# A change to a kernel

A Trainium2 kernel in Tile. Each change is traced through the code before it is run; then its result is given, and at the end why.

## The inputs

From the reference program:

~~~python
D_MODEL = 1024
BATCH = 1
SEQ = 256
DEPTH = 2
N_MIXERS = 2
RET_HEADS = 4
RET_QK_DIM = D_MODEL // RET_HEADS
RET_V_DIM = 2 * RET_QK_DIM
RET_CHUNK = 128
RET_IN_DIM = 2 * RET_HEADS * RET_QK_DIM + 2 * RET_HEADS * RET_V_DIM
NSA_HEADS = 16
NSA_GROUPS = 4
NSA_HPG = NSA_HEADS // NSA_GROUPS
NSA_HEAD_DIM = D_MODEL // NSA_HEADS
NSA_KV_DIM = NSA_GROUPS * NSA_HEAD_DIM
NSA_IN_DIM = D_MODEL + 6 * NSA_KV_DIM + 3 * NSA_HEADS
CMP_BLOCK = 32
CMP_STRIDE = 16
CMP_HIDDEN = 256
SEL_BLOCK = 64
SEL_TOP = 16
WINDOW = 512
Q_BLOCK = 128
FORCED_SCORE = 1e4
INVALID_SCORE = -1.0
D_FF = 2816
FFN_RES = 0.5
DN_ALPHA = (2 * DEPTH) ** 0.25
DN_BETA = (8 * DEPTH) ** -0.25
LN_EPS = 1e-5
GN_EPS = 1e-6
NEG_INF = -1e30
ADA_GAIN = 0.1
N_RET_LAYERS = (DEPTH + 1) // 2
N_NSA_LAYERS = DEPTH // 2
kernel_name = 'hybrid_retention_nsa_macaron_deepnorm'
_drawn_inputs = setup_inputs
def setup_inputs(seed: int = 0) -> dict:
    key = jax.random.key(seed)
    ks = jax.random.split(key, 20)
    def w(k, shape, fan_in, gain=1.0):
        return jax.random.normal(k, shape, jnp.float32) * (gain * fan_in ** -0.5)
    D = D_MODEL
    dh = NSA_HEAD_DIM
    return {
        'x': jax.random.normal(ks[0], (BATCH, SEQ, D), jnp.float32),
        'c': jax.random.normal(ks[1], (BATCH, D), jnp.float32),
        'ada_w': w(ks[2], (DEPTH, D, 9 * D), D, ADA_GAIN),
        'ada_b': 0.01 * jax.random.normal(ks[3], (DEPTH, 9 * D), jnp.float32),
        'ln_g': 1.0 + 0.02 * jax.random.normal(ks[4], (DEPTH, 3, D), jnp.float32),
        'ln_b': 0.02 * jax.random.normal(ks[5], (DEPTH, 3, D), jnp.float32),
        'ffn_w_in': w(ks[6], (DEPTH, 2, D, 2 * D_FF), D),
        'ffn_w_out': w(ks[7], (DEPTH, 2, D_FF, D), D_FF, DN_BETA),
        'ret_w_in': w(ks[8], (N_RET_LAYERS, D, RET_IN_DIM), D),
        'ret_w_out': w(ks[9], (N_RET_LAYERS, RET_HEADS * RET_V_DIM, D), RET_HEADS * RET_V_DIM, DN_BETA),
        'nsa_w_in': w(ks[10], (N_NSA_LAYERS, D, NSA_IN_DIM), D),
        'nsa_w_out': w(ks[11], (N_NSA_LAYERS, D, D), D, DN_BETA),
        'nsa_pe_k': 0.1 * jax.random.normal(ks[12], (N_NSA_LAYERS, CMP_BLOCK, dh), jnp.float32),
        'nsa_pe_v': 0.1 * jax.random.normal(ks[13], (N_NSA_LAYERS, CMP_BLOCK, dh), jnp.float32),
        'nsa_ck_w1': w(ks[14], (N_NSA_LAYERS, CMP_BLOCK * dh, CMP_HIDDEN), CMP_BLOCK * dh),
        'nsa_ck_w2': w(ks[15], (N_NSA_LAYERS, CMP_HIDDEN, dh), CMP_HIDDEN),
        'nsa_cv_w1': w(ks[16], (N_NSA_LAYERS, CMP_BLOCK * dh, CMP_HIDDEN), CMP_BLOCK * dh),
        'nsa_cv_w2': w(ks[17], (N_NSA_LAYERS, CMP_HIDDEN, dh), CMP_HIDDEN),
    }
def setup_inputs(seed=0):
    import zlib
    import numpy as np
    out = dict(_drawn_inputs(seed))
    spreads = {}
    factors = {'ada_b': 6.242, 'nsa_pe_k': 8.0, 'nsa_pe_v': 5.138, 'nsa_ck_w1': 3.168, 'nsa_ck_w2': 3.226}
    for name, (base, spread) in spreads.items():
        noise = np.random.default_rng([zlib.crc32(name.encode()), seed]).standard_normal(out[name].shape)
        drawn = base * np.exp(spread * noise) if base else spread * noise
        out[name] = jnp.asarray(drawn.astype(out[name].dtype))
    for name, factor in factors.items():
        out[name] = (out[name] * factor).astype(out[name].dtype)
    return out
~~~

## The kernel

This version passes the check below. Parts that the changes do not touch are left out, as marked.

~~~python
from contextlib import ExitStack
import numpy as np
import concourse.bass as bass
import concourse.tile as tile
from concourse import mybir
from concourse._compat import with_exitstack
F32 = mybir.dt.float32
F32R = mybir.dt.float32r
AF = mybir.ActivationFunctionType
ALU = mybir.AluOpType
AX = mybir.AxisListType
PSUM = bass.MemoryType.PSUM
DRAM = bass.MemoryType.DRAM
P = 128
D = 1024
KT = D // P
SEQ = 256
DFF = 2816
NF = DFF // P
CH = 2048
RH, RQK, RV = 4, 256, 512
NH, NG, DH = 16, 4, 64
HPG = NH // NG
NCMP, CMPB = 15, 32
HID = 256
NEG = -1e30
FAR = 1e33
ALPHA = float((2 * 2) ** 0.25)
# ... lines 29 to 32 left out
AHEAD = 2
FAR_AHEAD = 3
VCOLS = 1536
def stream_plan():
    plan = []
    def ffn(l, f):
        first = l == 0 and f == 0
        done = 0
        for i in range(NF):
            if not (first and i < NHEAD):
                plan.append(("in", l, f, i))
            elif i < KT:
                plan.append(("in0", l, f, i))
            while done < NF // 2 - TAIL and 2 * done + 3 <= i and not (first and i < NHEAD):
                plan.append(("out", l, f, done))
                done += 1
        plan.extend(("out", l, f, j) for j in range(done, NF // 2))
    ffn(0, 0)
    plan += [("rv", 0, 0), ("rv", 0, 1), ("rg", 0, 0), ("rg", 0, 1), ("rq", 0), ("rk", 0), ("rq", 1), ("rk", 1)]
    for h in range(1, RH):
        if h > 1:
            plan += [("rq", h), ("rk", h)]
        plan += [("rv", h, 0), ("rv", h, 1), ("rg", h, 0), ("rg", h, 1), ("ro", 2 * h - 2), ("ro", 2 * h - 1)]
# ... lines 56 to 63 stand in the diff
PLAN = stream_plan()
WHERE = {c: n for n, c in enumerate(PLAN)}
@with_exitstack
def tile_model(ctx, tc, io):
    nc = tc.nc
    V, A, G, T = nc.vector, nc.scalar, nc.gpsimd, nc.tensor
    const = ctx.enter_context(tc.tile_pool(name="const", bufs=1))
    wpool = ctx.enter_context(tc.tile_pool(name="wpool", bufs=2))
    work = ctx.enter_context(tc.tile_pool(name="work", bufs=2))
    psm = ctx.enter_context(tc.tile_pool(name="psm", bufs=4, space=PSUM))
    psy = ctx.enter_context(tc.tile_pool(name="psy", bufs=4, space=PSUM))
    dram = ctx.enter_context(tc.tile_pool(name="dram", bufs=1, space=DRAM))
    def bank(name, pool=None):
        pool = pool or psm
        return pool.tile([P, 512], F32, name=name, tag="y" if pool is psy else "m")
    def t4(name, shape=(P, D), dtype=F32):
        return work.tile(list(shape), dtype, name=name, tag="t4", bufs=7)
    def row_of(src, offset, name):
        r = t4(name)
        nc.sync.dma_start(r, bass.AP(tensor=src.tensor, offset=src.offset + offset, ap=[[0, P], [1, D]]))
        return r
    adab = const.tile([P, 2, 72], F32, name="adab")
    A.dma_start(adab, io["ada_b"])
    mhalf = const.tile([P, 1], F32, name="mhalf")
    G.memset(mhalf, -0.5)
    warm = const.tile([P, 1], F32, name="warm")
    A.activation(warm, mhalf, AF.Silu)
    cb = const.tile([P, D], F32, name="cb")
    nc.sync.dma_start(cb, bass.AP(tensor=io["c"].tensor, offset=io["c"].offset, ap=[[0, P], [1, D]]))
    A.activation(cb, cb, AF.Silu)
# ... lines 94 to 97 left out
    x_dram = [dram.tile([P, 2, D], F32, name=f"x_dram{s}") for s in range(5)]
    r_dram = [dram.tile([3 * KT, P], F32, name=f"r_dram{s}") for s in range(6)]
    def rstd_of(var, eps, name):
        r = work.tile([P, 1], F32, name=name, tag="rstd", bufs=4)
        G.tensor_scalar(r, var, eps, 1.0, op0=ALU.add, op1=ALU.mult)
        G.tensor_tensor(r, r, mhalf, op=ALU.pow)
# ... lines 104 to 110 left out
    ada_at, ada_tiles = [0], []
    def ada_fetch():
        l, m, k = ada_order[ada_at[0]]
        ada_at[0] += 1
        w = wpool.tile([P, D], F32, name="ada_w", tag="ada", bufs=3)
        nc.sync.dma_start(w, io["ada_w"][l, m, k])
        ada_tiles.append((l, m, k, w))
    def ada_run():
        l, m, k, w = ada_tiles.pop(0)
        u = m * KT + k
        V.scalar_tensor_tensor(w, w, 1.0, cb, op0=ALU.mult, op1=ALU.mult, accum_out=mod[:, l, u:u + 1])
# ... lines 122 to 127 left out
    ada_plan = [0, 0, 0, 0]
    def tick(at):
        n0, u0, n1, u1 = ada_plan
        while ada_tiles:
            ada_run()
        if n0 <= at < n1:
            upto = u0 - (u0 - u1) * (at - n0 + 1) // (n1 - n0)
            while ada_at[0] < min(upto, len(ada_order)):
# ... lines 136 to 143 left out
    def to_rows(s, first, n):
        def run():
            ps = bank(f"psr{s}_{first}")
            T.transpose(ps[:n * KT, :P], cols[:, s, first:first + n].rearrange("p a b -> p (a b)"), ident)
            r = work.tile([2 * KT, P], F32, name="rows", tag="rows", bufs=2)
            A.activation(r[:n * KT], ps[:n * KT, :P], AF.Copy)
            later.append([1, lambda: nc.sync.dma_start(r_dram[s][first * KT:(first + n) * KT], r[:n * KT])])
# ... lines 151 to 174 left out
        G.tensor_scalar(g, g, 1.0, rw, op0=ALU.add, op1=ALU.mult)
# ... lines 176 to 181 left out
            raws[n] = wpool.tile([P, CH], F32, name="raw", tag="raw", bufs=3)
            nc.sync.dma_start(raws[n], io["w"][n])
            fetched[0] += 1
    def prefetch(upto, vcols=VCOLS):
        while split[0] <= min(upto, len(PLAN) - 1):
            n = split[0]
            fetch(n)
            raw = raws.pop(n)
            hi = wpool.tile([P, CH], F32R, name="wh", tag="wh", bufs=5)
            lo = wpool.tile([P, CH], F32R, name="wl", tag="wl", bufs=5)
            for a in range(0, CH, CH if n else CH // 2):
                cs = slice(a, a + (CH if n else CH // 2))
                A.activation(hi[:, cs], raw[:, cs], AF.Copy)
            for e, a, b in ((V, 0, vcols), (G, vcols, CH)):
                e.tensor_tensor(lo[:, a:b], raw[:, a:b], hi[:, a:b].bitcast(F32), op=ALU.subtract)
            chunks[n] = (hi, lo)
            split[0] += 1
    def get(key, n=SEQ, ahead=AHEAD, vcols=VCOLS, far=FAR_AHEAD):
        at = WHERE[key]
        prefetch(at + ahead, vcols)
        tick(at)
        if far:
            fetch(split[0] - 1 + far)
        return [x.rearrange("p (k n) -> p k n", n=n) for x in chunks.pop(at)]
# ... lines 206 to 219 left out
    def out_side(y, t, half, w, j, f, first, last):
        (hi, lo), (fh, fl) = w, f
        cs = slice(half * 512, half * 512 + 512)
# ... lines 223 to 227 left out
        G.tensor_scalar(hi, x, 1.0, 0.0, op0=ALU.mult, op1=ALU.add)
        G.tensor_tensor(lo, x, hi.bitcast(F32), op=ALU.subtract)
    def split_psum(hi, lo, ps):
        A.activation(hi, ps, AF.Copy)
        return V.tensor_tensor(lo, ps, hi.bitcast(F32), op=ALU.subtract)
    class Parts:
        def __init__(self, total):
            self.tiles, self.total = {}, total
        def pair(self, j):
            if j not in self.tiles:
                self.tiles[j] = (work.tile([P, 2, SEQ], F32R, name="fh", tag="fh", bufs=5),
                                 work.tile([P, 2, SEQ], F32R, name="fl", tag="fl", bufs=5))
            return self.tiles[j]
        def at(self, i):
            h, l = self.pair(i // 2)
            return h[:, i % 2], l[:, i % 2]
    def banks_y(s):
        return [[bank(f"y{s}_{t}_{h}", psy) for h in range(2)] for t in range(2)]
    def outs(ys, parts, w, i):
        for t in range(2):
            for j in range(2):
                for h in range(2):
                    out_side(ys[t], t, h, w, j, parts.at(i + j), i + j == 0, False)
    def tail(ys, parts, ws, t, mid=None):
# ... lines 252 to 262 left out
    class Norm:
# ... lines 264 to 277 left out
        def half(self, t, h, y):
# ... lines 279 to 282 left out
            cs = slice(h * 512, h * 512 + 512)
# ... lines 284 to 286 left out
        def end(self, t):
# ... lines 288 to 292 left out
            for h in range(2):
                cs = slice(h * 512, h * 512 + 512)
# ... lines 295 to 297 left out
        def turn(self, t, hT, pool=None):
            for q in range(2):
                ps = bank(f"pst{self.s}_{t}_{q}", pool)
                for j in range(4):
                    k = 4 * q + j
                    T.transpose(ps[:, j * P:(j + 1) * P], self.u[t][:, k * P:(k + 1) * P], ident)
                hh, hl = [x[:, 4 * q:4 * q + 4, t * P:(t + 1) * P] for x in hT]
                last = split_psum(hh, hl, ps.rearrange("p (a b) -> p a b", a=4))
            return last
        def post(self, now):
            self.ln = self.ln_rows()
            def run(t):
                x, mv, r = self.x[t], self.mv[t], self.r[t]
                nm = work.tile([P, 1], F32, name="nm", tag="nm", bufs=2)
                G.tensor_scalar(nm, mv[:, 0:1], r, -1.0, op0=ALU.mult, op1=ALU.mult)
                G.tensor_scalar(x, x, r, nm, op0=ALU.mult, op1=ALU.add)
                G.tensor_tensor(x, x, self.ln[0], op=ALU.mult)
                G.tensor_tensor(x, x, self.ln[1], op=ALU.add)
                store = lambda: nc.sync.dma_start(x_dram[self.s][:, t, :], x)
                if now:
                    store()
                else:
                    later.append([2, store])
# ... lines 321 to 325 left out
    class Ffn:
# ... lines 327 to 331 left out
        def enter(self, ctx, hT):
            self.hT = hT
            self.pool = ctx.enter_context(tc.tile_pool(name=f"ffn{self.s}", bufs=2, reuse_waits="tile"))
# ... lines 335 to 342 left out
        def head(self, t, mid=None):
# ... lines 344 to 356 left out
            def turn():
                pt = bank(f"pat{self.s}_{t}")
                for i, sa in enumerate(sas):
                    T.transpose(pt[:, i * P:(i + 1) * P], sa, ident)
                ptv = pt.rearrange("p (a b) -> p a b", b=P)
                for i in range(0, HEAD, 2):
                    n = min(2, HEAD - i)
                    split_psum(*[x[:, :n, t * P:(t + 1) * P] for x in self.parts.pair(i // 2)], ptv[:, i:i + n])
# ... lines 365 to 384 left out
        def tail(self, t, mid=None):
# ... lines 386 to 388 left out
    def start(ffn):
        hh, hl = ffn.hT
        pss = [bank(f"p0_{i}", psm if i < 4 else psy) for i in range(NHEAD)]
        for k in range(KT):
# ... lines 393 to 403 left out
            for a, hs in ((hi, (hh, hl)), (lo, (hh,))):
                for i in range(NHEAD):
                    for u in range(2):
                        ps = pss[i][:, u * SEQ:(u + 1) * SEQ]
                        cs = slice(i * SEQ + u * P, i * SEQ + u * P + P)
# ... lines 409 to 415 left out
    class Retention:
# ... lines 417 to 419 left out
        def enter(self, ctx, hT):
            self.hT = hT
            self.pool = ctx.enter_context(tc.tile_pool(name="ret", bufs=1, reuse_waits="tile"))
# ... lines 423 to 425 left out
        def head(self, t, mid=None):
# ... lines 427 to 464 left out
        def scores(self, h, q, k):
            (qh, ql), (kh, kl) = q, k
            ps = bank(f"ps{h}")
            for j in range(2):
                o = ps[:, 0:SEQ] if j == 0 else ps[:, SEQ:SEQ + P]
                js, qs = slice(j * P, (j + 1) * P), slice(j * P, SEQ)
                for d in range(2):
                    T.matmul(o, kh[:, d, js], qh[:, d, qs], start=d == 0, stop=False)
                    T.matmul(o, kh[:, d, js], ql[:, d, qs], start=False, stop=False)
                    T.matmul(o, kl[:, d, js], qh[:, d, qs], start=False, stop=d == 1)
            s32 = self.pool.tile([P, 384], F32, name="s32", tag="s32")
            sh = self.pool.tile([P, 384], F32R, name="sh", tag="sh")
            sl = self.pool.tile([P, 384], F32R, name="sl", tag="sl")
            V.tensor_tensor(s32[:, :SEQ], ps[:, :SEQ], self.dec[:, h], op=ALU.mult)
            V.tensor_tensor(s32[:, SEQ:], ps[:, SEQ:384], self.dec[:, h, :P], op=ALU.mult)
            A.activation(sh, s32, AF.Copy)
            V.tensor_tensor(sl, s32, sh.bitcast(F32), op=ALU.subtract)
            return sh, sl
        def heads_out(self, h, s, v, sg):
            (vh, vl), turns = v, []
            for t in range(2):
                po = bank(f"po{h}_{t}")
# ... lines 487 to 499 left out
                def turn(t=t, on=on):
                    pt = bank(f"pto{h}_{t}")
                    for j in range(4):
                        T.transpose(pt[:, j * P:(j + 1) * P], on[:, j * P:(j + 1) * P], ident)
                    ptv = pt.rearrange("p (c a b) -> p c a b", c=2, a=2)
                    for c in range(2):
                        fh, fl = [x[:, :, t * P:(t + 1) * P] for x in self.parts.pair(2 * h + c)]
                        split_psum(fh, fl, ptv[:, c])
                turns.append(turn)
            return turns
        def body(self, first, ada):
            nc.sync.dma_start(self.dec, io["decay"])
            ada_plan[:] = [WHERE[("rg", 0, 1)], ada_at[0], WHERE[("rk", 3)], ada]
            w = get(("rg", 0, 1), 512)
            for t in range(2):
                self.rows("rg", 0, 1, self.pg, t, w)
            v = self.values(0, self.pv)
            sg = self.silu(0, self.pg)
            q, k = self.cols("rq", 0), self.cols("rk", 0)
            q1 = self.cols("rq", 1)
            s = self.scores(0, q, k)
            k1 = self.cols("rk", 1)
            turns = self.heads_out(0, s, v, sg)
            q, k = q1, k1
            for h in range(1, RH):
# ... lines 525 to 529 left out
                s = self.scores(h, q, k)
                sg = self.silu(h, self.full("rg", h))
                turns = self.heads_out(h, s, v, sg)
                if h == RH - 1:
                    self.norm = Norm(self.s)
                    self.norm.load_ab()
                if h == 1:
                    self.ys = banks_y(self.s)
                for c in (2 * h - 2, 2 * h - 1):
                    if c < 8 - TAIL:
                        outs(self.ys, self.parts, get(("ro", c), D), 2 * c)
            for f in turns:
                f()
        def tail(self, t, mid=None):
            if t == 0:
                self.wt = [get(("ro", j), D, 0) for j in range(8 - TAIL, 8)]
            tail(self.ys, self.parts, self.wt, t, mid)
    class Sparse:
        def __init__(self, s):
            self.s = s
            self.parts = Parts(8)
        def enter(self, ctx, hT):
            self.hT = hT
            pool = self.pool = ctx.enter_context(tc.tile_pool(name="nsa", bufs=1, reuse_waits="tile"))
            self.c = {}
            for name, shape in (("dist", [P, 2, P]), ("slope", [P, NH]), ("cbias", [P, 2, NH, 16]),
                                ("cmask", [P, 2, 16]), ("pe", [P, 2, 16]), ("w2", [P, 2, 2, DH])):
# ... lines 557 to 559 left out
            gw = t4("gw", (P, KT, 48))
            nc.sync.dma_start(gw, io["gate_w"])
            A.activation(gh, gw, AF.Copy)
            G.tensor_tensor(gl, gw, gh.bitcast(F32), op=ALU.subtract)
        def head(self, t, mid=None):
            if t == 0:
                self.w = [get(("nv", 0), 512, 0), get(("nv", 1), 512, 0), get(("nkc",), ahead=0)]
                self.vals = self.pool.tile([P, 2, 512], F32, name="vals")
                self.kc = self.pool.tile([P, 2, SEQ], F32, name="kc", tag="pT", bufs=3)
            p = bank(f"pnv{t}")
            for c in range(2):
                a_side(p, self.w[c], range(4 * c, 4 * c + 4), t, self.hT)
            A.activation(self.vals[:, t], p, AF.Copy)
            if mid is not None:
                mid()
            p = bank(f"pnkc{t}")
            a_side(p[:, :SEQ], self.w[2], range(KT), t, self.hT)
            A.activation(self.kc[:, t], p[:, :SEQ], AF.Copy)
        def pair(self, key, off=0):
            w = get(key)
            p = bank("p" + "".join(map(str, key)))
            for m in range(2):
                b_side(p[:, m * SEQ:(m + 1) * SEQ], w, m * P, P, self.hT)
            return p
        def gates(self):
# ... lines 585 to 591 stand in the diff
                    T.transpose(p[:, t * 48:(t + 1) * 48], ge[:, t * P:(t + 1) * P], ident[:48, :48])
                self.gt = self.pool.tile([P, 2, 48], F32, name="gt")
                V.tensor_scalar(self.gt, p[:, :96].rearrange("p (a b) -> p a b", a=2), 1.0, None, op0=ALU.add)
                V.reciprocal(self.gt, self.gt)
# ... lines 596 to 602 stand in the diff
                    i = pv[gp * 64:gp * 64 + 64, :, par:SEQ]
                    if par:
# ... lines 605 to 611 stand in the diff
                src = bass.AP(tensor=src.tensor, offset=src.offset, ap=[list(src.ap[0]), [2, 16], [16, NCMP]])
                V.tensor_tensor(bt[:, :, g * NCMP:(g + 1) * NCMP], src,
                                self.c["pe"][:, n, :, None].to_broadcast([P, 16, NCMP]), op=ALU.add)
            A.activation(bh, bt, AF.Copy)
            V.tensor_tensor(bl, bt, bh.bitcast(F32), op=ALU.subtract)
            return bh, bl
        def hidden(self, n, wk, b):
            bh, bl = b
            ph = bank(f"ph{n}")
            o = ph[:60, :HID]
            for c in range(2):
                wh, wl = get((wk, c), HID)
                for k in range(8):
                    kk = 8 * c + k
# ... lines 626 to 646 stand in the diff
            p = bank("pkcmp")
            for m in range(2):
                T.matmul(p[:64, :60], self.c["w2"][:, 0, m], ht[:, m], start=m == 0, stop=m == 1)
            pv = p[:64, :60].rearrange("p (g n) -> p g n", g=NG)
            self.kc12 = kc = [self.pool.tile([P, NG, 16], F32R, name=f"kc{x}") for x in (1, 2)]
            for x in kc:
                G.tensor_scalar(x, ident[:, :NG * 16].rearrange("p (g n) -> p g n", g=NG), 0.0, 0.0, op0=ALU.mult, op1=ALU.add)
            for hf in range(2):
                split_psum(*[x[hf * 64:hf * 64 + 64, :, :NCMP] for x in kc], pv)
        def vals_cmp(self, ht):
            p = bank("pvcmp")
            for g in range(NG):
                for m in range(2):
                    T.matmul(p[:NCMP, g * DH:(g + 1) * DH], ht[:, m, g * NCMP:(g + 1) * NCMP],
                             self.c["w2"][:, 1, m], start=m == 0, stop=m == 1)
            self.vc = self.pool.tile([NCMP, NG, DH], F32, name="vc")
            V.tensor_copy(self.vc, p[:NCMP, :NG * DH].rearrange("p (g n) -> p g n", g=NG))
        def keys(self, p):
            k12 = [self.pool.tile([P, 2, 2, SEQ], F32R, name=f"k{x}", tag=f"k{x}") for x in (1, 2)]
            for br in range(2):
                src = p[br * 64:br * 64 + 64].rearrange("p (g n) -> p g n", g=2)
                split_psum(*[x[0:64, :, br] for x in k12], src)
            for x, e in zip(k12, (A, G)):
                i, o = x[0:64].rearrange("p g b n -> p (g b n)"), x[64:128].rearrange("p g b n -> p (g b n)")
                if e is A:
                    A.activation(o, i.bitcast(F32), AF.Copy)
                else:
                    G.tensor_scalar(o, i.bitcast(F32), 1.0, 0.0, op0=ALU.mult, op1=ALU.add)
# ... lines 675 to 681 stand in the diff
                A.activation(qs[0:64, par::2], src, AF.Copy, scale=DH ** -0.5)
                V.scalar_tensor_tensor(qs[64:128, par::2], src, DH ** -0.5, qs[0:64, par::2].bitcast(F32),
                                       op0=ALU.mult, op1=ALU.subtract)
            return qs
        def group(self, g, qs, k):
            w = lambda name, shape, bufs=2: self.pool.tile(shape, F32, name=name, tag=name, bufs=bufs)
            return dict(g=g, qs=qs, k=k, e=[None, None, None],
                        sums=w("sums", [P, 2, 2, 2, 2]), nmax=w("nmax", [P, 2, 2, 2, 2]),
                        ec=w("ec", [P, 2, HPG, 16]), cm=w("cm", [P, 2, HPG]), cs=w("cs", [P, 2, HPG]))
        def scores(self, a, pr):
            g, e = a["g"], a["e"]
            k1, k2 = [x[:, g % 2] for x in a["k"]]
            dist = self.c["dist"]
            if pr == 0:
                e[0] = t4(f"e{g}_0", (P, HPG, 2, P))
            e[1 + pr] = t4(f"e{g}_{1 + pr}", (P, 2, 2, SEQ))
            for hd in (2 * pr, 2 * pr + 1):
                sl = self.c["slope"][:, g * HPG + hd:g * HPG + hd + 1]
                q = [a["qs"][:, hd, t * P:(t + 1) * P] for t in range(2)]
# ... lines 701 to 709 stand in the diff
                                       x[:, :SEQ].rearrange("p (b n) -> p b n", b=2), op0=ALU.mult, op1=ALU.add)
# ... lines 711 to 759 stand in the diff
                    if todo[n] is None:
                        T.transpose(o[:16], ec[:, t, hd], ident)
                    elif t == 0:
                        T.transpose(o, e[0][:, hd, todo[n][0]], ident)
                    else:
                        br, j = todo[n]
                        T.transpose(o, e[1 + hd // 2][:, hd % 2, br, j * P:(j + 1) * P], ident)
                pT = self.pool.tile([P, 512], F32, name="pT", tag="pT", bufs=3)
                if todo[n] is None:
                    A.activation(pT[:16], pt[:16], AF.Copy)
                    ready.append((self.vc[:, g], pT[:NCMP]))
                else:
# ... lines 772 to 840 stand in the diff
                self.wt = [get(("no", j), D, 0) for j in range(4 - TAIL, 4)]
# ... lines 842 to 848 stand in the diff
    stages[0].enter(inner, h)
    start(stages[0])
    for s, part in enumerate(stages):
        part.body(NHEAD if s == 0 else HEAD, ada_by[s])
        norm = part.norm
        if s == 5:
            for t in range(2):
                part.tail(t, lambda: norm.half(t, 0, part.ys[t]))
                norm.half(t, 1, part.ys[t])
                norm.end(t)
# ... lines 859 to 872 stand in the diff
        inner = ExitStack()
        nxt.enter(inner, h)
        prefetch(at + 3)
        nxt.head(0, lambda: norm.turn(1, h, psy))
        prefetch(at + 4)
        nxt.head(1)
        norm.post(s == 3)
    inner.close()
def blocks(w):
    return w.reshape(-1, P, w.shape[1]).transpose(1, 0, 2)
def chunk(inp, key):
    kind = key[0]
    cat = np.concatenate
    if kind in ("in", "in0", "out"):
        _, l, f, i = key
        if kind == "out":
            return blocks(inp["ffn_w_out"][l, f][2 * i * P:(2 * i + 2) * P])
        w = inp["ffn_w_in"][l, f]
        if kind == "in":
            return blocks(cat([w[:, i * P:(i + 1) * P], w[:, DFF + i * P:DFF + (i + 1) * P]], 1))
        r = w[i * P:(i + 1) * P]
        n = NHEAD * P
        return np.stack([r[:, :n].reshape(P, NHEAD, P), r[:, DFF:DFF + n].reshape(P, NHEAD, P)], 2)
# ... lines 896 to 905 left out
    if kind in ("ck", "cv"):
        return blocks(inp[f"nsa_{kind}_w1"][0][key[1] * 1024:(key[1] + 1) * 1024])
    if kind == "no":
        return blocks(inp["nsa_w_out"][0][2 * key[1] * P:(2 * key[1] + 2) * P])
    w = inp["nsa_w_in"][0]
    kv = [w[:, D + 256 * j:D + 256 * (j + 1)] for j in range(6)]
    if kind == "nkc":
        return blocks(kv[0])
    if kind == "nvc":
        return blocks(kv[1])
    if kind == "nv":
        return blocks(cat([kv[3], kv[5]], 1)[key[1] * 512:(key[1] + 1) * 512])
    if kind == "nq":
# ... lines 919 to 921 left out
def constants():
    f = np.float32
    i = np.arange(P)
    lg = np.log(f(1.0) - np.exp2(f(-5.0) - np.arange(RH, dtype=f)))
    d = np.arange(SEQ)[None, :] - i[:, None]
    decay = np.where(d[:, None, :] >= 0, np.exp(lg[None, :, None] * np.maximum(d, 0)[:, None, :].astype(f)), 0.0)
    decay = (decay * RQK ** -0.5).astype(f)
    far = (P + i[:, None] - i[None, :]).astype(f)
    near = np.where(i[:, None] >= i[None, :], i[:, None] - i[None, :], FAR).astype(f)
    slopes = np.exp2(f(-8.0) * np.arange(1, NH + 1, dtype=f) / f(NH)).astype(f)
    end = np.arange(16) * 16 + CMPB - 1
    t = i[:, None] + P * np.arange(2)[None, :]
    dc = t[:, :, None] - end
    ok = (dc >= 0) & (np.arange(16) < NCMP)
    cbias = np.where(ok[:, :, None, :], -slopes[:, None] * dc[:, :, None, :].astype(f), f(NEG)).astype(f)
    return {
        "ident": np.eye(P, dtype=f),
        "decay": np.ascontiguousarray(decay),
        "dist": np.ascontiguousarray(np.stack([far, near], 1)),
        "slope": np.ascontiguousarray(np.broadcast_to(-slopes, (P, NH))),
        "cbias": np.ascontiguousarray(cbias),
        "cmask": np.ascontiguousarray(ok.astype(f)),
    }
def layout(inp):
    c = np.ascontiguousarray
    x = inp["x"][0]
    out = {
        "x": c(x.reshape(2, P, D).transpose(1, 0, 2)),
        "xT": c(x.T.reshape(KT, P, SEQ).transpose(1, 0, 2)),
        "c": c(inp["c"][0]),
        "ada_w": c(inp["ada_w"].transpose(0, 2, 1).reshape(2, 9, KT, P, D)),
        "ada_b": c(inp["ada_b"].reshape(2, 72, P).transpose(2, 0, 1)),
        "ln_cols": c(np.stack([inp["ln_g"], inp["ln_b"]]).reshape(2, 6, KT, P).transpose(3, 0, 1, 2)),
        "ln_rows": c(np.stack([inp["ln_g"], inp["ln_b"]]).reshape(2, 6, D)),
        "gate_w": c(blocks(inp["nsa_w_in"][0][:, D + 6 * 256:])),
        "pe": c(np.stack([inp["nsa_pe_k"][0], inp["nsa_pe_v"][0]]).reshape(2, 16, P).transpose(2, 0, 1)),
        "w2": c(np.stack([inp["nsa_ck_w2"][0], inp["nsa_cv_w2"][0]]).reshape(2, 2, P, DH).transpose(2, 0, 1, 3)),
    }
    w = np.empty((len(PLAN), P, CH), np.float32)
    for n, key in enumerate(PLAN):
        w[n] = chunk(inp, key).reshape(P, CH)
    out["w"] = w
    out.update(constants())
    return out
def kernel(**inputs):
    import concourse.bacc as bacc
    from concourse.bass_utils import run_bass_kernel_spmd
    arrays = layout({k: np.asarray(v) for k, v in inputs.items()})
    nc = bacc.Bacc("TRN2", target_bir_lowering=False, num_devices=1, dynamic_dma_scratch_size=1024)
    io = {k: nc.dram_tensor(f"in_{k}", a.shape, mybir.dt.from_np(a.dtype), kind="ExternalInput").ap()
# ... lines 972 to 978 stand in the diff
~~~

## The check

Each version is built for the chip and then run in the instruction-level simulator with its race detector on. The run must end, and the outputs must be finite and agree with the reference within bounds. A version can fail by a data race, a semaphore race, a deadlock, NaN or inf, wrong values, a read of memory that it has not written, or a refusal by the build. The simulator fills memory that was never written with NaN and refuses most reads of bytes that still belong to an earlier tile. Tile gives a tile its slot at its first write; tiles of one tag take their slots in the order in which the code first writes them, while other ready work may be reordered; a deadlock over slots is found when the kernel is built.

## Change 1, to the kernel above

~~~diff
--- before.py
+++ after.py
@@ -56,8 +56,8 @@
     plan += [("ro", 6), ("ro", 7)]
     ffn(0, 1)
     ffn(1, 0)
-    plan += [("nv", 0), ("nv", 1), ("nkc",), ("nvc",), ("nk", 0), ("ck", 0), ("ck", 1), ("nq", 0)]
-    plan += [("cv", 0), ("cv", 1), ("nq", 1), ("nk", 1), ("nq", 2), ("nq", 3)]
+    plan += [("nv", 0), ("nv", 1), ("nkc",), ("nvc",), ("nk", 0), ("nq", 0), ("nq", 1)]
+    plan += [("ck", 0), ("ck", 1), ("cv", 0), ("cv", 1), ("nk", 1), ("nq", 2), ("nq", 3)]
     plan += [("no", j) for j in range(4)]
     ffn(1, 1)
     return plan
@@ -585,7 +585,8 @@
             p = bank("pgate")
             b_side(p[:48, :SEQ], self.gw, 0, 48, self.hT)
             ge = self.pool.tile([48, SEQ], F32, name="ge", tag="ge")
-            A.activation(ge, p[:48, :SEQ], AF.Exp, scale=-1.0)
+            V.tensor_scalar(ge, p[:48, :SEQ], -1.0, 80.0, op0=ALU.mult, op1=ALU.min)
+            A.activation(ge, ge, AF.Exp)
             def turn():
                 p = bank("pgt")
                 for t in range(2):
@@ -596,7 +597,7 @@
             return turn
         def windows(self, n, p):
             pv = p.rearrange("p (m n) -> p m n", m=2)
-            tt = t4(f"tt{n}", (P, NG, SEQ))
+            tt = wpool.tile([P, NG, SEQ], F32, name=f"tt{n}", tag="ada", bufs=3)
             for gp in range(2):
                 for par in range(2):
                     o = tt[par * 64:par * 64 + 64, gp::2, 0:SEQ - par]
@@ -605,7 +606,7 @@
                         A.activation(o, i, AF.Copy)
                     else:
                         V.tensor_copy(o, i)
-            bt = t4(f"bt{n}", (P, 16, NG * NCMP))
+            bt = wpool.tile([P, 16, NG * NCMP], F32, name=f"bt{n}", tag="ada", bufs=3)
             bh, bl = [t4(f"b{n}{x}", (P, 16, NG * NCMP), F32R) for x in range(2)]
             for g in range(NG):
                 src = tt[:, g, :]
@@ -626,21 +627,24 @@
                     T.matmul(o, bh[:, kk], wh[:, k], start=kk == 0, stop=False)
                     T.matmul(o, bh[:, kk], wl[:, k], start=False, stop=False)
                     T.matmul(o, bl[:, kk], wh[:, k], start=False, stop=kk == 15)
-            hx = self.pool.tile([60, HID], F32, name="hx", tag="hx")
-            hu = self.pool.tile([60, HID], F32, name="hu", tag="hu")
+            hx = self.pool.tile([60, HID], F32, name="hx", tag="hx", bufs=2)
+            c0 = float(np.sqrt(2.0 / np.pi))
             V.tensor_copy(hx, o)
+            hu = self.pool.tile([60, HID], F32, name="hu", tag="hu", bufs=2)
             G.tensor_tensor(hu, hx, hx, op=ALU.mult)
-            c0 = float(np.sqrt(2.0 / np.pi))
             G.tensor_scalar(hu, hu, 0.044715 * c0, c0, op0=ALU.mult, op1=ALU.add)
             G.tensor_tensor(hu, hu, hx, op=ALU.mult)
-            A.activation(hu, hu, AF.Tanh)
-            V.scalar_tensor_tensor(hx, hu, 1.0, hx, op0=ALU.add, op1=ALU.mult)
+            V.tensor_scalar(hu, hu, -2.0, 80.0, op0=ALU.mult, op1=ALU.min)
+            A.activation(hu, hu, AF.Exp)
+            V.tensor_scalar(hu, hu, 1.0, None, op0=ALU.add)
+            V.reciprocal(hu, hu)
+            V.tensor_tensor(hx, hu, hx, op=ALU.mult)
             def turn():
                 p = bank(f"pht{n}")
                 for m in range(2):
                     T.transpose(p[:, m * 60:(m + 1) * 60], hx[:, m * P:(m + 1) * P], ident[:60, :60])
                 ht = self.pool.tile([P, 2, 60], F32, name="ht", tag=f"ht{n}")
-                A.activation(ht, p[:, :120].rearrange("p (a b) -> p a b", a=2), AF.Copy, scale=0.5)
+                A.activation(ht, p[:, :120].rearrange("p (a b) -> p a b", a=2), AF.Copy)
                 return ht
             return turn
         def keys_cmp(self, ht):
@@ -675,7 +679,7 @@
             return k12
         def queries(self, g):
             p = self.pair(("nq", g))
-            qs = t4(f"qs{g}", (P, HPG, SEQ), F32R)
+            qs = wpool.tile([P, HPG, SEQ], F32R, name=f"qs{g}", tag="ada", bufs=3)
             qv = p.rearrange("p (m n) -> p m n", m=2)
             for par in range(2):
                 src = qv[par * 64:par * 64 + 64]
@@ -701,9 +705,6 @@
                 x, y = bank(f"px{g}_{hd}", psy), bank(f"py{g}_{hd}", psy)
                 for n, kk in enumerate((k1, k2)):
                     T.matmul(x[:, :SEQ], q[0], kk[:, :, :P], start=n == 0, stop=n == 1)
-                for t in range(2):
-                    for n in range(2):
-                        T.matmul(x[:, SEQ + 16 * t:SEQ + 16 * t + 16], q[t], self.kc12[n][:, g], start=n == 0, stop=n == 1)
                 for n, kk in enumerate((k1, k2)):
                     T.matmul(y, q[1], kk.rearrange("p b n -> p (b n)"), start=n == 0, stop=n == 1)
                 V.scalar_tensor_tensor(e[0][:, hd], dist[:, 1:2, :].to_broadcast([P, 2, P]), sl,
@@ -711,49 +712,57 @@
                 V.scalar_tensor_tensor(e[1 + pr][:, hd % 2], dist.rearrange("p j n -> p (j n)")[:, None, :]
                                        .to_broadcast([P, 2, SEQ]), sl,
                                        y.rearrange("p (b n) -> p b n", b=2), op0=ALU.mult, op1=ALU.add)
-                V.tensor_tensor(a["ec"][:, :, hd], x[:, SEQ:SEQ + 32].rearrange("p (t n) -> p t n", t=2),
-                                self.c["cbias"][:, :, g * HPG + hd], op=ALU.add)
             hs = slice(2 * pr, 2 * pr + 2)
             V.tensor_reduce(a["nmax"][:, pr, 0], e[0][:, hs], axis=AX.X, op=ALU.max, negate=True)
             V.tensor_reduce(a["nmax"][:, pr, 1], e[1 + pr], axis=AX.X, op=ALU.max, negate=True)
-            if pr == 1:
-                ec, cm = a["ec"], a["cm"]
-                V.tensor_reduce(cm, ec, axis=AX.X, op=ALU.max)
-                ev = ec.rearrange("p a b c -> p (a b) c")
-                G.tensor_tensor(ev, ev, cm.rearrange("p a b -> p (a b)")[:, :, None].to_broadcast([P, 8, 16]),
-                                op=ALU.subtract)
+        def scores_cmp(self, a):
+            g, ec, cm = a["g"], a["ec"], a["cm"]
+            x = bank(f"pxc{g}")
+            for hd in range(HPG):
+                for t in range(2):
+                    o = x[:, (t * HPG + hd) * 16:(t * HPG + hd + 1) * 16]
+                    for n in range(2):
+                        T.matmul(o, a["qs"][:, hd, t * P:(t + 1) * P], self.kc12[n][:, g], start=n == 0, stop=n == 1)
+            V.tensor_tensor(ec, x[:, :P].rearrange("p (t h n) -> p t h n", t=2, h=HPG),
+                            self.c["cbias"][:, :, g * HPG:(g + 1) * HPG], op=ALU.add)
+            V.tensor_reduce(cm, ec, axis=AX.X, op=ALU.max)
+            ev = ec.rearrange("p a b c -> p (a b) c")
+            G.tensor_tensor(ev, ev, cm.rearrange("p a b -> p (a b)")[:, :, None].to_broadcast([P, 8, 16]),
+                            op=ALU.subtract)
+        def gates_of(self, g):
+            return self.gt[:, :, g * 12:(g + 1) * 12].rearrange("p t (h b) -> p t h b", b=3)
+        def exps_cmp(self, a):
+            g, ec, cs = a["g"], a["ec"], a["cs"]
+            A.activation(ec, ec, AF.Exp)
+            V.tensor_reduce(cs, ec, axis=AX.X, op=ALU.add)
+            V.reciprocal(cs, cs)
+            G.tensor_tensor(cs, cs, self.gates_of(g)[:, :, :, 0], op=ALU.mult)
+            for t in range(2):
+                G.tensor_tensor(ec[:, t], ec[:, t], self.c["cmask"][:, t, None, :].to_broadcast([P, HPG, 16]),
+                                op=ALU.mult)
+                G.tensor_tensor(ec[:, t], ec[:, t], cs[:, t, :, None].to_broadcast([P, HPG, 16]), op=ALU.mult)
         def exps(self, a, pr):
-            g, e, nmax, sums, ec, cs = (a[x] for x in ("g", "e", "nmax", "sums", "ec", "cs"))
-            views = [[e[0][:, 2 * pr + h] if t == 0 else e[1 + pr][:, h] for h in range(2)] for t in range(2)]
-            for t in range(2):
-                for h in range(2):
-                    for br in range(2):
-                        x = views[t][h][:, br]
-                        A.activation(x, x, AF.Exp, bias=nmax[:, pr, t, h, br:br + 1],
-                                     accum_out=sums[:, pr, t, h, br:br + 1])
-            gv = self.gt[:, :, g * 12:(g + 1) * 12].rearrange("p t (h b) -> p t h b", b=3)
-            V.reciprocal(sums[:, pr], sums[:, pr])
-            G.tensor_tensor(sums[:, pr], sums[:, pr], gv[:, :, 2 * pr:2 * pr + 2, 1:], op=ALU.mult)
-            for t in range(2):
-                for h in range(2):
-                    for br in range(2):
-                        x = views[t][h][:, br]
-                        G.tensor_scalar(x, x, sums[:, pr, t, h, br:br + 1], 0.0, op0=ALU.mult, op1=ALU.add)
-            if pr == 1:
-                A.activation(ec, ec, AF.Exp)
-                V.tensor_reduce(cs, ec, axis=AX.X, op=ALU.add)
-                V.reciprocal(cs, cs)
-                G.tensor_tensor(cs, cs, gv[:, :, :, 0], op=ALU.mult)
-                for t in range(2):
-                    G.tensor_tensor(ec[:, t], ec[:, t], self.c["cmask"][:, t, None, :].to_broadcast([P, HPG, 16]),
-                                    op=ALU.mult)
-                    G.tensor_tensor(ec[:, t], ec[:, t], cs[:, t, :, None].to_broadcast([P, HPG, 16]), op=ALU.mult)
-        def mix(self, a, t, mid=None):
+            g, e, nmax, sums = (a[x] for x in ("g", "e", "nmax", "sums"))
+            every = [(t, h, br) for t in range(2) for h in range(2) for br in range(2)]
+            view = lambda t, h, br: (e[0][:, 2 * pr + h] if t == 0 else e[1 + pr][:, h])[:, br]
+            def one(t, h, br):
+                x = view(t, h, br)
+                A.activation(x, x, AF.Exp, bias=nmax[:, pr, t, h, br:br + 1], accum_out=sums[:, pr, t, h, br:br + 1])
+                if br == 1 and h == 1:
+                    s = sums[:, pr, t]
+                    V.reciprocal(s, s)
+                    G.tensor_tensor(s, s, self.gates_of(g)[:, t, 2 * pr:2 * pr + 2, 1:], op=ALU.mult)
+                    for i in every:
+                        if i[0] == t:
+                            x = view(*i)
+                            G.tensor_scalar(x, x, sums[:, pr, t, i[1], i[2]:i[2] + 1], 0.0, op0=ALU.mult, op1=ALU.add)
+            return [lambda i=i: one(*i) for i in every]
+        def mix(self, a, t):
             g, e, ec = a["g"], a["e"], a["ec"]
             todo = [(br, j) for j in range(t + 1) for br in range(2)] + [None]
-            po = bank(f"pno{g}_{t}")
             ready = []
-            def turn(n):
+            def turn():
+                n = len(ready)
                 pt = bank(f"ppt{g}_{t}_{n}")
                 for hd in range(HPG):
                     o = pt[:, hd * P:(hd + 1) * P]
@@ -772,69 +781,80 @@
                     br, j = todo[n]
                     A.activation(pT, pt, AF.Copy)
                     ready.append((self.vals[:, j, br * 256 + g * DH:br * 256 + (g + 1) * DH], pT))
-            turn(0)
-            turn(1)
-            if mid is not None:
-                mid()
-            for n in range(len(todo)):
-                T.matmul(po[:64, :], *ready[n], start=n == 0, stop=n == len(todo) - 1)
-                if n + 2 < len(todo):
-                    turn(n + 2)
-            fh, fl = self.parts.pair(g)
-            pov = po[:64].rearrange("p (h n) -> p h n", h=HPG)
-            for par in range(2):
-                o, l = [x[par * 64:par * 64 + 64, :, t * P:(t + 1) * P] for x in (fh, fl)]
-                split_psum(o, l, pov[:, par::2])
+            def begin():
+                turn()
+                turn()
+            def run(between, n_between=2, after=None):
+                po = bank(f"pno{g}_{t}")
+                for n in range(len(todo)):
+                    for _ in range(n_between):
+                        if between:
+                            between.pop(0)()
+                    T.matmul(po[:64, :], *ready[n], start=n == 0, stop=n == len(todo) - 1)
+                    if n + 2 < len(todo):
+                        turn()
+                    elif n + 2 == len(todo) and after is not None:
+                        after()
+                fh, fl = self.parts.pair(g)
+                pov = po[:64].rearrange("p (h n) -> p h n", h=HPG)
+                for par in range(2):
+                    o, l = [x[par * 64:par * 64 + 64, :, t * P:(t + 1) * P] for x in (fh, fl)]
+                    split_psum(o, l, pov[:, par::2])
+            return begin, run
         def body(self, first, ada):
-            ada_plan[:] = [WHERE[("nvc",)], ada_at[0], WHERE[("nq", 1)], ada]
+            ada_plan[:] = [0, 0, 0, 0]
+            pv = self.pair(("nvc",))
             p = bank("pkct")
             for m in range(2):
                 for t in range(2):
                     T.transpose(p[:, m * SEQ + t * P:][:, :P], self.kc[:, t, m * P:(m + 1) * P], ident)
             bk = self.windows(0, p)
-            pv = self.pair(("nvc",))
             bv = self.windows(1, pv)
             k = self.keys(self.pair(("nk", 0)))
-            hk = self.hidden(0, "ck", bk)
             q0 = self.queries(0)
             gt = self.gates()
-            hk = hk()
-            gt()
-            self.keys_cmp(hk)
             a = self.group(0, q0, k)
             self.scores(a, 0)
-            self.exps(a, 0)
+            gt()
             self.scores(a, 1)
-            self.exps(a, 1)
+            es = self.exps(a, 0) + self.exps(a, 1)
+            for f in es[:8]:
+                f()
+            q1 = self.queries(1)
+            hk = self.hidden(0, "ck", bk)
+            for f in es[8:]:
+                f()
             hv = self.hidden(1, "cv", bv)
-            q = self.queries(1)
-            hv = hv()
-            for g in (1, 2):
-                b = self.group(g, q, k)
-                def both(pr):
-                    self.scores(b, pr)
-                    if g == 1 and pr == 0:
-                        self.vals_cmp(hv)
-                self.mix(a, 0, lambda: both(0))
-                self.exps(b, 0)
-                self.mix(a, 1, lambda: both(1))
-                self.exps(b, 1)
+            self.keys_cmp(hk())
+            self.scores_cmp(a)
+            self.exps_cmp(a)
+            b = self.group(1, q1, k)
+            self.scores(b, 0)
+            self.vals_cmp(hv())
+            self.scores(b, 1)
+            self.scores_cmp(b)
+            for g in range(4):
+                m0, m1 = self.mix(a, 0), self.mix(a, 1)
+                m0[0]()
+                if g in (1, 2):
+                    b = self.group(g + 1, q, k)
+                    self.scores(b, 0)
+                    self.scores(b, 1)
+                    self.scores_cmp(b)
+                if g < 3:
+                    self.exps_cmp(b)
+                    es = self.exps(b, 0) + self.exps(b, 1)
+                m0[1](es, 2, m1[0])
+                m1[1](es)
                 a = b
-                if g == 1:
+                if g == 0:
                     k = self.keys(self.pair(("nk", 1)))
-                q = self.queries(g + 1)
-            b = self.group(3, q, k)
-            self.scores(b, 0)
-            self.exps(b, 0)
-            self.scores(b, 1)
-            self.exps(b, 1)
-            self.mix(a, 0)
-            self.mix(a, 1)
-            self.norm = Norm(self.s)
-            self.ys = banks_y(self.s)
-            outs(self.ys, self.parts, get(("no", 0), D), 0)
-            self.mix(b, 0)
-            self.mix(b, 1)
+                if g < 2:
+                    q = self.queries(g + 2)
+                if g == 2:
+                    self.norm = Norm(self.s)
+                    self.ys = banks_y(self.s)
+                    outs(self.ys, self.parts, get(("no", 0), D), 0)
             self.norm.load_ab()
         def tail(self, t, mid=None):
             if t == 0:
@@ -842,7 +862,7 @@
             tail(self.ys, self.parts, self.wt, t, mid)
     stages = [Ffn(0), Retention(1), Ffn(2), Ffn(3), Sparse(4), Ffn(5)]
     starts = [None, ("rv", 0, 0), ("in", 0, 1, 0), ("in", 1, 0, 0), ("nv", 0), ("in", 1, 1, 0)]
-    ada_by = [40, 64, 92, 122, 136, 144]
+    ada_by = [40, 70, 106, 144, 144, 144]
     new_h = lambda: tuple(work.tile([P, KT, SEQ], F32R, name=n, tag=n, bufs=1) for n in ("hh", "hl"))
     inner = ExitStack()
     h = new_h()
@@ -859,14 +879,15 @@
             break
         nxt = stages[s + 1]
         at = WHERE[starts[s + 1]]
-        prefetch(at + 1)
+        prefetch(at, 512)
         h = new_h()
         part.tail(0, lambda: norm.half(0, 0, part.ys[0]))
         norm.half(0, 1, part.ys[0])
         norm.end(0)
-        prefetch(at + 2, 512)
+        prefetch(at + 1, 512)
         part.tail(1, lambda: norm.turn(0, h))
         norm.half(1, 0, part.ys[1])
+        prefetch(at + 2, 512)
         norm.half(1, 1, part.ys[1])
         norm.end(1)
         inner.close()
@@ -972,7 +993,7 @@
           for k, a in arrays.items()}
     io["out"] = nc.dram_tensor("out_0", (SEQ, D), F32, kind="ExternalOutput").ap()
     with tile.TileContext(nc) as tc:
-        if True:
+        with tc.manual_schedule(engines=None):
             tile_model(tc, io)
     r = run_bass_kernel_spmd(nc, [{f"in_{k}": a for k, a in arrays.items()}], core_ids=[0])
     return np.asarray(r.results[0]["out_0"]).reshape(1, SEQ, D)
~~~

### Trace

1. Hunks in order.
- Plan: `nq 0`, `nq 1` move ahead of `ck`, `cv`; tags `raw` (3), `wh`/`wl` (5).
- `gates`: VectorE clamp into `ge`, in-place Exp.
- `windows`: `tt`, `bt` move from `t4` (7 slots) to tag `ada` (3).
- `hidden`: `hx`, `hu` get 2 slots; Tanh becomes Exp and reciprocal; scale 0.5 dropped.
- `queries`: `qs` moves to `ada`.
- `scores`: compressed matmuls leave for `scores_cmp` (bank `pxc`, tag `m`); `exps_cmp` split off; `exps` returns 8 closures.
- `mix`: `begin`/`run`; `po` allocated in `run`.
- `body`: reordered, `ada_plan` zeroed.
- `ada_by` changed; prefetch distances shortened; `tc.manual_schedule(engines=None)`.

2. Do the gets follow the plan? `body` calls nvc, nk0, nq0, nq1, ck0, ck1, cv0, cv1, nk1 (end of g=0), nq2, nq3, no0. That is the new list. Each get splits 2 ahead, so at most 3 to 4 of 5 `wh` slots are live. At a boundary the old code split three next-stage chunks by the second tail; the new code splits one, then two, then three. Pressure falls.

3. Is all adaLN work fetched before Sparse? Units: 2·9·8 = 144. Stage 3 now ends at 144. `tick` runs `while ada_tiles: ada_run()` on every get, before the range test, so the three gets in Sparse `head` drain any leftover `ada_w`. The Ffn plan range and the `cols` hooks are left out. Every target is at or above the old one, so `mod` is ready no later than before.

4. Arithmetic. 0.5·x·(1+tanh u) = x/(1+exp(−2u)). New code: `hu = min(-2u, 80)`, Exp, +1, reciprocal, times `hx`; dropping scale 0.5 is right. exp(80) ≈ 5.5e34 is finite in fp32; for large u Exp gives 0 and the factor is 1. The gate is 1/(1+exp(min(−p,80))), transposed through TensorE with finite values. The clamp reads one PSUM input, 48 partitions, on VectorE: legal.

5. Tag `ada`, 4096 bytes per partition each (`bt` 16·60·4 = 3840). First writes: tt0, bt0, tt1, bt1, qs0, qs1, qs2, qs3. bt1 is fourth and needs a free slot: tt0's last reader is the add into bt0, written earlier. qs0 needs bt0 or tt1 released, both read inside `windows`. qs1 takes another. qs2 is written at the end of g=0; qs0's last reader is `scores_cmp(a)` in the preamble. qs3 at the end of g=1; qs1's last reader is `scores_cmp(b)` in the preamble. No writer waits on a later reader.

6. Tag `t4`, 7 slots. After `windows`: bh0, bl0, bh1, bl1 = 4. `scores(a,0)` adds e0_0, e0_1 = 6; `scores(a,1)` adds e0_2 = 7. That is the limit, provided no earlier `t4` tile waits on later code. `gw` is read in `enter`; `norm.post(s == 3)` stores at once for the stage before Sparse. Norm's tile allocation is left out. `hidden(0)` frees two, `hidden(1)` two more, both before `scores(b,0)`, which with `scores(b,1)` brings the count to 6.
g=0: no new `e`; group 0 frees three by the end of m1. g=1: group 1 holds 3, group 2 takes 3: 6. g=2: same, 6, then `Norm` is built with only group 3's three live. g=3: none added. The count never passes 7.

7. Tags with 2 slots: `sums`, `nmax`, `ec`, `cm`, `cs`. Group 2's `ec` is first written in `scores_cmp(b)` at g=1; group 0's `ec` was last read by the `todo[n] is None` transpose in m1 of g=0. Group 3 likewise follows group 1. `nmax`/`sums` of group g are consumed during trip g−1. All earlier in code.

8. Are `e` and `ec` finished before `mix` transposes them? Group 0: `es[:8]`, `es[8:]` and `exps_cmp(a)` run in the preamble. For later groups `es` has 16 closures. m0 has 3 `todo` entries, popping 6; m1 has 5, popping 10. Total 16, so all run in trip g−1. The closure with h=1, br=1 is the fourth of its t, after all four `accum_out` writes to `sums[:, pr, t]`. At g=3 `es` is the list emptied at g=2, and `if between` skips. `gt()` precedes every `gates_of` use.

9. Tag `pT`, 3 slots, shared with `kc` (dead after `pkct`). Label m0's tiles A0–A2, m1's B0–B4. Order: A0, A1, mm0, A2, mm1, then `n + 2 == len(todo)` at n=1 calls `after`: B0, B1, then mm2. Live before mm2: A2, B0, B1 = 3; B1 needs A1, read by mm1, already issued. In m1, B2 is written after mm0 with A2 and B0 released; B3, B4 likewise. `n = len(ready)` advances because each turn appends once. No cycle.

10. PSUM tag `m`, 4 banks. `pv` stays live over `pkct`: 2. In m0: `po` plus up to three `pt` banks (A2, B0, B1), each freed by its ScalarE copy, which needs only a `pT` slot from step 9. In m1 the old `po` is freed by `split_psum`. `pxc` is consumed at once. Tag `y`: `banks_y` takes all four at the end of g=2, after group 3's last `scores` read x, y; g=3 uses only `psm`.

11. `scores_cmp` accumulation. Eight groups of 16 columns, offsets (t·4+hd)·16 up to 128, run one after another, two matmuls each. The Trainium skill, PSUM — Partial Sum Buffer, states that a first matmul clears the written-bits of the bank, not the data, and warns against two groups open at once. Each group closes before the next opens, so finished columns survive. The view `p t h n` = [P,2,4,16] matches `ec` and the `cbias` slice. `kc12` is written by `keys_cmp(hk())` just before; column 15 is zeroed and masked by `cbias` −1e30. Fully masked rows give exp(0), sum 16, then `cmask` zero.

12. Other names. `self.vc` is written by `vals_cmp(hv())` before the loop. Group 2 uses `k` from nk1, group 1 the old `k`; `k1`/`k2` have one slot, and group 1's scores precede the rewrite. `outs(..., 0)` reads `parts.pair(0)`, written at g=0. `hx` with 2 slots holds both until `hk()`, `hv()`. Growth: 1024 bytes each for `hx` and `hu`; the total cannot be formed from the printed lines.

13. `manual_schedule(engines=None)` is taken here to hold each engine to code order. If it holds each engine to code order, steps 5–10 already tested that order: every slot wait in the Sparse stage points at a reader earlier in code. The left-out stages cannot be tested against it. Dependencies still come from tile accesses, so in-place ScalarE/VectorE/GpSimd chains on `hu`, `ge`, `sums` are tracked.

14. Weighing. No printed line gives a certain fault. The tightest point is e0_2 as seventh `t4` tile, closed by `norm.post(s == 3)` and by `hidden(0)` not needing a `t4` slot; next is B1 in `pT`, closed by mm1 preceding `after()`. Residual risks: a slot deadlock under the manual schedule, then SBUF space. The version is expected to pass.

Verdict before the run: it passes the check (chance of passing: 66 in 100).

### Result

The version passed the check.

## Why change 1 passed

A near version deadlocked:

~~~text
DeadlockException: Deadlock detected!
Tile raw_8298 (needed by I-8299, InstDMACopy from kernel.py::183) is waiting for a slot of tag 'raw' (without tag= or offset=, a tile's tag is its name) of pool 'wpool' (bufs=3); all of that tag's slots are held by raw_7987, raw_8062, raw_8126.
Tile b11_8266 (needed by I-8272, InstTensorTensor from kernel.py::616) is waiting for a slot of tag 't4' of pool 'work' (bufs=7); all of that tag's slots are held by b00_8049, b01_8050, b10_8265, bt1_8264, e0_0_8214, e0_1_8215, e0_2_8240.
If the tiles on a line above must be live at the same time, raise bufs= for their tag or give some of them another tag.
  line 993, in kernel: with tile.TileContext(nc) as tc:
~~~

From that version to this one:

~~~diff
--- before.py
+++ after.py
@@ -586,5 +586,6 @@
             b_side(p[:48, :SEQ], self.gw, 0, 48, self.hT)
             ge = self.pool.tile([48, SEQ], F32, name="ge", tag="ge")
-            A.activation(ge, p[:48, :SEQ], AF.Exp, scale=-1.0)
+            V.tensor_scalar(ge, p[:48, :SEQ], -1.0, 80.0, op0=ALU.mult, op1=ALU.min)
+            A.activation(ge, ge, AF.Exp)
             def turn():
                 p = bank("pgt")
@@ -597,5 +598,5 @@
         def windows(self, n, p):
             pv = p.rearrange("p (m n) -> p m n", m=2)
-            tt = t4(f"tt{n}", (P, NG, SEQ))
+            tt = wpool.tile([P, NG, SEQ], F32, name=f"tt{n}", tag="ada", bufs=3)
             for gp in range(2):
                 for par in range(2):
@@ -606,5 +607,5 @@
                     else:
                         V.tensor_copy(o, i)
-            bt = t4(f"bt{n}", (P, 16, NG * NCMP))
+            bt = wpool.tile([P, 16, NG * NCMP], F32, name=f"bt{n}", tag="ada", bufs=3)
             bh, bl = [t4(f"b{n}{x}", (P, 16, NG * NCMP), F32R) for x in range(2)]
             for g in range(NG):
@@ -634,5 +635,6 @@
             G.tensor_scalar(hu, hu, 0.044715 * c0, c0, op0=ALU.mult, op1=ALU.add)
             G.tensor_tensor(hu, hu, hx, op=ALU.mult)
-            A.activation(hu, hu, AF.Exp, scale=-2.0)
+            V.tensor_scalar(hu, hu, -2.0, 80.0, op0=ALU.mult, op1=ALU.min)
+            A.activation(hu, hu, AF.Exp)
             V.tensor_scalar(hu, hu, 1.0, None, op0=ALU.add)
             V.reciprocal(hu, hu)
@@ -808,4 +810,5 @@
                     T.transpose(p[:, m * SEQ + t * P:][:, :P], self.kc[:, t, m * P:(m + 1) * P], ident)
             bk = self.windows(0, p)
+            bv = self.windows(1, pv)
             k = self.keys(self.pair(("nk", 0)))
             q0 = self.queries(0)
@@ -815,5 +818,4 @@
             gt()
             self.scores(a, 1)
-            bv = self.windows(1, pv)
             es = self.exps(a, 0) + self.exps(a, 1)
             for f in es[:8]:
~~~

The tightest place is tag `t4`, `bufs=7`. The rule comes from the code and the message: a tile's first write needs a free slot of its tag, so a holder must be releasable without that write.

In the near version `bv = self.windows(1, pv)` stood after `self.scores(a, 1)`, with `bt` in `t4`. The message lists seven holders: b00, b01, e0_0, e0_1, e0_2, bt1, b10. b11 was the eighth. bt1 and b10 are inputs of `V.tensor_tensor(bl, bt, bh.bitcast(F32), ...)`, the write of b11 itself. b00 and b01 are read in `hidden(0, ...)`, the `e` tiles last in `mix`, all later in code and likely held behind that write by `manual_schedule`. The wait of raw_8298 likely follows: the VectorE subtract in `prefetch` that frees a `raw` tile queues behind it. The build found this, so no program reached a chip.

Here `windows(1, pv)` runs before any `scores`, and `bt` sits in tag `ada`. `t4` holds 4 window tiles, then 3 `e` tiles: 7. Both `hidden` calls free 4 before group 1 adds 3. By count either edit alone stays within 7 (not run).

The kernel before the change had `bt` in `t4` too, with the same early `windows(1, pv)`, and its `hidden(0, "ck", bk)` stood ahead of every `scores`, so in code order the last reads of b00 and b01 came before any `e` tile.

The trace in hindsight. Step 6 decided it: 4 window tiles plus e0_0, e0_1, e0_2 give 7 of 7 `t4` slots, with both `hidden` calls ahead of group 1's scores.

Step 2 is false in "at most 3 to 4 of 5 `wh` slots are live": `prefetch(at + 4)` precedes `nxt.head(1)`, so nv0, nv1, nkc, nvc and nk0 hold 5 of 5; those lines are unchanged.

Steps 3, 6 and 12 rested on left-out lines (the `cols` hooks, Norm's tiles, the space total), step 13 on a guess about `manual_schedule`. The pass settles, for the build and the simulator, that the space fits, that no slot deadlock arises and that `mod` is ready in time.

To carry over. When a change under `manual_schedule` reorders calls that draw tiles from one shared tag, count the live tiles at each first write in code order, including temporaries that the writing instruction itself reads, and check that the count stays within `bufs` without help from readers later in the code.
